# A change to a kernel

A Trainium2 kernel in raw Bass. Each change is traced through the code before it is run; then its result is given, and at the end why.

## The inputs

From the reference program:

~~~python
D_MODEL = 1024
BATCH = 1
SEQ = 512
DEPTH = 1
GRID_W = 64
CTX_LEN = 256
NA_HEADS = 8
NA_HEAD_DIM = 64
NA_WIDTH = NA_HEADS * NA_HEAD_DIM
NA_KH = 8
NA_KW = 16
NA_QB_W = 16
NA_KB_W = NA_QB_W + NA_KW
NA_NCB = GRID_W // NA_QB_W
HG_HEADS = 4
HG_DK = 128
HG_WIDTH = HG_HEADS * HG_DK
HG_CHUNK = 64
MIX_WIDTH = NA_WIDTH + HG_WIDTH
IN_COLS = 3 * NA_WIDTH + 5 * HG_WIDTH
PEER_HEADS = 8
PEER_NKEYS = 128
PEER_EXPERTS = PEER_NKEYS * PEER_NKEYS
PEER_TOPK = 16
PEER_DQ = 256
PEER_BLOCK = 128
N_MOD = 6
EPS = 1e-6
DEPTH_2 = 2
BLOCK = 128
RET_HEADS = 4
RET_DIM = 128
SB_HEADS = 8
SB_DIM = 64
DIFF_HEADS = 8
DIFF_DIM = 64
REL_BUCKETS = 32
REL_MAX_DIST = 128
D_FF = 2816
CONV_W = 3
ALPHA = (2 * DEPTH_2) ** 0.25
BETA = (8 * DEPTH_2) ** -0.25
LN_EPS = 1e-5
ROPE_BASE = 10000.0
RET_W = RET_HEADS * RET_DIM
SB_W = SB_HEADS * SB_DIM
EVEN_IN = 4 * RET_W + 3 * SB_W
EVEN_SPLITS = [RET_W, 2 * RET_W, 3 * RET_W, 4 * RET_W, 4 * RET_W + SB_W, 4 * RET_W + 2 * SB_W]
def setup_inputs(seed=0):
    out = dict(first_inputs(seed))
    for name, value in second_inputs(seed + 1).items():
        if name != "x":
            out[name + "_2"] = value
    return out
def setup_inputs(seed=0):
    import zlib
    import numpy as np
    out = dict(_drawn_inputs(seed))
    spreads = {}
    factors = {'b_mod': 4.555,
     'norm1': 4.495,
     'norm2': 13.128,
     'na_rpb': 8.0,
     'hg_lb': 4.556,
     'hg_norm': 5.717,
     'lam_q1_2': 8.0,
     'lam_k1_2': 8.0,
     'lam_q2_2': 42.44,
     'lam_k2_2': 33.528,
     'subln_g_2': 27.516,
     'conv_b_2': 6.339}
    for name, (base, spread) in spreads.items():
        noise = np.random.default_rng([zlib.crc32(name.encode()), seed]).standard_normal(out[name].shape)
        drawn = base * np.exp(spread * noise) if base else spread * noise
        out[name] = jnp.asarray(drawn.astype(out[name].dtype))
    for name, factor in factors.items():
        out[name] = (out[name] * factor).astype(out[name].dtype)
    return out
~~~

## The kernel

This version passes the check below. Parts that the changes do not touch are left out, as marked.

~~~python
from contextlib import ExitStack
import concourse.bass as bass
import numpy as np
from concourse import mybir
F32 = mybir.dt.float32
F32R = mybir.dt.float32r
U32 = mybir.dt.uint32
U8 = mybir.dt.uint8
ALU = mybir.AluOpType
ACT = mybir.ActivationFunctionType
AX = mybir.AxisListType
P = 128
D = 1024
KT = D // P
S = 512
C = 256
GRID_W, ROWS = 64, 8
NA_HEADS, NA_KH, NA_KW, QB, KB = 8, 8, 16, 16, 32
NCB = GRID_W // QB
KC0 = [min(max(QB * b - NA_KW // 2, 0), GRID_W - KB) for b in range(NCB)]
DR, DC = 2 * NA_KH - 1, 2 * NA_KW - 1
BIAS_W = KB + QB
HG_HEADS, HG_UNIT = 4, 128
PEER_HEADS, NKEYS, TOPK = 8, 128, 16
SLOTS = PEER_HEADS * TOPK
TT = S // P
RET_HEADS, SB_HEADS, DIFF_HEADS = 4, 8, 8
D_FF = 2816
FT = D_FF // P
DEPTH_2 = 2
ALPHA = (2 * DEPTH_2) ** 0.25
LAM_INIT = 0.8 - 0.6 * float(np.exp(-0.3 * 1))
EPS, LN_EPS = 1e-6, 1e-5
MASKED = -1e30
LN_MIN = 2.0 ** -63
LN_EXP, SILU = "natural_log_exp_and_others", "silu_and_others"
BLK = 8
NSLOT = 4
NROW = 8
PARTS = [(0, 16 * a, 16 * b) for a, b in ((0, 1), (1, 2), (2, 4), (4, 8))] + [(j, 0, SLOTS) for j in range(1, TT)]
EXP_AT = [0, 4, 16, 36, 94, 184, 312]
EARLY, EARLY_IN_WQ, EARLY_FROM = 24, 20, 5
COPY_ROWS = 256
COPIES = 2 * NKEYS * NKEYS // COPY_ROWS
POOL_COPIES = NA_HEADS // 2 * NCB + 12
SECTIONS = [("mod1", 16), ("q", 4), ("k", 4), ("v", 4), ("hq", 4), ("zf", 4), ("zb", 4), ("i", 4), ("g", 4),
# ... lines 47 to 50 left out
FIRST, NCHUNK = {}, 0
# ... lines 52 to 65 left out
WHOLE = [(FIRST[_name], dict(SECTIONS)[_name]) for _name in ("mod1", "mod2", "mod3")]
def nth_split(c):
    return c - sum(n for first, n in WHOLE if first < c)
# ... lines 69 to 73 left out
NORM_FROM = {name: KT * j for j, name in enumerate(("h1", "hc", "h2", "x2", "x3", "x4", "x5", "out"))}
PARAMS = [("norm1", KT), ("norm2", KT), ("norm_f", KT), ("b_mod", 48), ("hg_lb", 16), ("hg_norm", HG_HEADS),
# ... lines 76 to 78 left out
PCOL, NPAR = {}, 0
# ... lines 80 to 82 left out
def build(nc, t):
    ctx = ExitStack()
    place = {}
    with ctx:
        def sb(name, shape, dt=F32):
            x = ctx.enter_context(nc.sbuf_tensor(name, shape, dt))
            n = int(np.prod(shape[1:])) * (1 if dt == U8 else 4)
            place[name] = (nc.sbuf_base - n, list(shape))
            return x
        def over(name, dt, shape=None, column=0):
            offset, whole = place[name]
            return nc.alloc_sbuf_tensor_at(f"{name}_{'r' if dt == F32R else 'f'}{column}", shape or whole, dt,
                                           offset=offset + 4 * column)
        def sem(name):
            return ctx.enter_context(nc.semaphore(name))
        RING = sb("RING", [P, NSLOT, BLK * P])
        RHI = sb("RHI", [P, NSLOT, BLK * P], F32R)
        XL, XC = sb("XL", [P, KT, S]), sb("XC", [P, KT, C])
        HL, HC = sb("HL", [P, KT, S]), sb("HC", [P, KT, C])
        AR = sb("AR", [P, 30720])
        PAR = sb("PAR", [P, NPAR])
        IDN, ONES = sb("IDN", [P, P]), sb("ONES", [P, P])
        IDN_R = sb("IDN_R", [P, P], F32R)
        MOD = sb("MOD", [P, 48, 2])
        CS = sb("CS", [P, 2 * KT + 30])
        A1, A2 = sb("A1", [P, KT, 2]), sb("A2", [P, KT])
        STAT = sb("STAT", [P, S])
        SMALL = sb("SMALL", [P, 256])
        RLO, HL_R, HC_R, XC_R = (over(n, F32R) for n in ("RING", "HL", "HC", "XC"))
        RHI_F = over("RHI", F32)
        PS = ctx.enter_context(nc.psum_tensor("PS", [P, 8 * 512], F32))
        PEER_UV = nc.dram_tensor("peer_uv", (NKEYS * NKEYS, 2 * D), F32, kind="Internal").ap()
        def bank(b, a=0, n=512):
            return PS[:, b * 512 + a:b * 512 + a + n]
        def ar(a, n):
            return AR[:, a:a + n]
        def par(name):
            a, n = PCOL[name]
            return PAR[:, a:a + n]
        s_in = sem("inputs_landed")
        w_landed = [sem(f"chunk_landed{j}") for j in range(NSLOT)]
        chunk_used = sem("chunk_used")
        phase = sem("phase_done")
        dve_step, act_step, pool_step = sem("vector_step"), sem("scalar_step"), sem("gpsimd_step")
        w_high, w_split = sem("chunk_high_parts"), sem("chunk_split")
        x_split = sem("activations_split")
        norm_out = sem("norm_out")
        s_out = sem("output_written")
        def barrier(eng, n):
            eng.drain().then_inc(phase, 1)
            eng.wait_ge(phase, 4 * n)
        def passing(eng, n):
            eng.drain().then_inc(phase, 1)
        class Steps:
            def __init__(self, eng, s):
                self.eng, self.s, self.n = eng, s, 0
            def done(self, ins):
                ins.then_inc(self.s, 1)
                self.n += 1
            def wait(self):
                self.eng.wait_ge(self.s, self.n)
        def weights(pe, c):
            pe.wait_ge(w_landed[c % NSLOT], 16 * (c // NSLOT + 1))
        def part(ring, c, a, n):
            return ring[:, c % NSLOT, a:a + n]
        def three_passes(out, stationary, moving, pe, start, stop):
            (sh, sl), (mh, ml) = stationary, moving
            pe.matmul(out, sh, mh, start=start, stop=False)
            pe.matmul(out, sh, ml, start=False, stop=False)
            return pe.matmul(out, sl, mh, start=False, stop=stop)
        QT = ar(0, 2048).rearrange("p (a b) -> p a b", a=4)
        KL = ar(2048, 2048).rearrange("p (a b) -> p a b", a=4)
        KC = ar(4096, 1024).rearrange("p (a b) -> p a b", a=4)
        V = ar(5120, 5120).rearrange("p (a b) -> p a b", a=10)
        HQ = ar(10240, 2048)
        Z = [ar(12288, 3072), ar(15360, 3072)]
        IV = ar(18432, 3072).rearrange("p (a b) -> p a b", a=6)
        G = ar(21504, 2048).rearrange("p (a b) -> p a b", a=4)
        VW = ar(12288, 4096).rearrange("p (a b) -> p a b", a=4)
        VC = ar(16384, 1024).rearrange("p (a b) -> p a b", a=4)
        MIX = ar(23552, 4096).rearrange("p (a b) -> p a b", a=8)
        EW = ar(27648, 3072)
        SQ = ar(0, 6144)
        def parts_at(a, n=KT):
            return over("AR", F32R, [P, n, S], a)
        over_mix = parts_at(23552)
        H1S, HCS, H2S = (over_mix, HL_R), (XC_R, HC_R), (parts_at(8192), parts_at(12288))
        MIXS, X2S, X4S = (parts_at(8192), over_mix), (over_mix, HL_R), (parts_at(16384), parts_at(20480))
        XFS = (parts_at(22528), parts_at(26624))
        FACTS = (parts_at(0, FT), parts_at(FT * S, FT))
        SB_CONST = over("AR", F32R, [P, 3, P])
        SBW = 1280
        SBS = [[over("AR", F32R, [P, SBW], 512 + SBW * (2 * j + x)) for x in range(2)] for j in range(2)]
        STRIPS = [[over(n, F32R, [P, 4, S], a) for n, a in x] for x in ((("XC", 0), ("HC", 0)),
                                                                        (("AR", 12288), ("AR", 14336)))]
        FULL = ar(FT * S, FT * S).rearrange("p (a b) -> p a b", a=FT)
        def rotary(eng, steps, src, dst, tmp):
            x1, x2 = (src.rearrange("p (n x) s -> p x n s", x=2)[:, x] for x in range(2))
            y1, y2 = (dst.rearrange("p (n x) s -> p x n s", x=2)[:, x] for x in range(2))
            cos, sin = (c.unsqueeze(1).to_broadcast([P, 2, S]) for c in (COS, SIN))
            ta, tb = (tmp[:, 1024 * j:1024 * j + 1024].rearrange("p (n s) -> p n s", n=2) for j in range(2))
            for y, c1, c2, op in ((y1, cos, sin, ALU.subtract), (y2, sin, cos, ALU.add)):
                eng.tensor_tensor(ta, x1, c1, ALU.mult)
                steps.done(eng.tensor_tensor(tb, x2, c2, ALU.mult))
                steps.wait()
                steps.done(eng.tensor_tensor(y, ta, tb, op))
                steps.wait()
        def unit(d, j, h):
            n = [4, 5, 0, 1, 2, 3][j] if d == 0 else [5, 4, 3, 2, 1, 0][j]
            return (TT * h + n if n < TT else 4 * TT + 2 * h + n - TT), n
        def slot(d, j):
            return (TT - 1 if d == 0 else 0) if j == 0 else unit(d, j + 1, 0)[1]
        HLF, HCF, XCF = (x[:].rearrange("p k s -> p (k s)") for x in (HL, HC, XC))
        BT = EW.rearrange("p (h k m) -> p h k m", h=NA_HEADS, k=NA_KH)
        HM = HLF[:, 3072:3584].bitcast(U8)
        MROWS = [ar(8192, 512), EW[:, 2048:2560], STAT[:]]
        def row_of(x, n):
            return x[32 * (n % 4):32 * (n % 4) + 32, P * (n % 16 // 4):P * (n % 16 // 4) + P]
        def turned_rows(b):
            return bank(b).rearrange("p (n x) -> p n x", x=32)[:, :, 0:2]
        NP_ = [HLF[:, 512 * j:512 * j + 512] for j in range(4)]
        NPT = [HLF[:, 2048 + 512 * j:2560 + 512 * j] for j in range(2)]
        NBM = [HCF[:, 256 * j:256 * j + 256] for j in range(4)]
        NA_STEPS = NA_HEADS // 2 * NCB
        HALVES = [slice(0, 64), slice(64, P)]
        NEGMAX, ROWSUM, ROWINV = (SMALL[:, 32 * j:32 * j + 32] for j in range(3))
        B = HLF[:, 0:3072]
        QE, AT, QK = [ar(0, 2048), ar(2048, 2048)], [ar(4096, 2048), ar(6144, 2048)], ar(8192, 2048)
        SS = [x.rearrange("p (h n v) -> p h n v", h=HG_HEADS, n=TT) for x in (XCF, HCF)]
        EB = [SMALL[:, 128 + 24 * d:152 + 24 * d] for d in range(2)]
        HG_BLOCKS = (4, 5, 0, 1, 2, 3)
        LB, OML = SMALL[:, 176:184], SMALL[:, 184:192]
        HT = ar(0, 4096).rearrange("p (a b) -> p a b", a=TT)
        KEYS = ar(4096, 2048).rearrange("p (a b) -> p a b", a=16)
        Q2 = ar(6144, 2048).rearrange("p (a b) -> p a b", a=4)
        SCALL = ar(16384, 2048 * TT).rearrange("p (t a b) -> p t a b", t=TT, a=16)
        SC = [SCALL[:, j] for j in range(TT)]
        SC2 = ar(24576, 2048).rearrange("p (a b) -> p a b", a=16)
        V16 = ar(26624, 256).rearrange("p (a b) -> p a b", a=16)
        I16 = ar(26880, 256).bitcast(U32).rearrange("p (a b) -> p a b", a=16)
        I16F = ar(27136, 256)
        TOP = ar(27392, 128).rearrange("p (a b) -> p a b", a=8)
        POS, POSH, POSL = (ar(27520 + 128 * j, 128).bitcast(U32) for j in range(3))
        POSHF, POSLF, SEL1, SEL2, EXPV = (ar(27904 + 128 * j, 128) for j in range(5))
        SUMV = ar(28544, 8)
        IDX = XCF[:, 0:512].bitcast(U32)
        GATE, RAW, GA = XCF[:, 512:1024], XCF[:, 1024:1536], XCF[:, 1536:2048]
        ROWS_UV = [ar(4096 + 2 * D * j, 2 * D) for j in range(6)] + [
            RHI_F[:, 2 * j:2 * j + 2, :].rearrange("p a b -> p (a b)") for j in range(2)]
        SC2_FIRST = HCF[:, 0:1024].rearrange("p (a b) -> p a b", a=8)
        WEIGHT = HCF[:, 1152:1664]
        EARLY_ROWS = [ar(28672, 2 * D), ar(24576, 2 * D), HLF[:, 0:2 * D], HLF[:, 2 * D:4 * D]]
        NEARLY = len(EARLY_ROWS)
        NSCALED = 6
        SCALED = [ar(28672 + D * j, D) for j in range(2)] + [HLF[:, D * j:D * j + D] for j in range(4)]
        four = lambda a: ar(a, 2048).rearrange("p (a b) -> p a b", a=4)
        RQ, RK, RG, SBQ, SBK, RV, SV, RQR, RKR = (four(2048 * j) for j in range(9))
        COS, SIN = ar(18432, 512), ar(18944, 512)
        DECAY = four(19456)
        PAST, NPAST, NTRI, NONE = (ar(21504 + 128 * j, 128) for j in range(4))
        SDEC = NP_
        RO = EW[:, 0:2048].rearrange("p (a b) -> p a b", a=4)
        RSQ = HLF[:, 0:2048].rearrange("p (a b) -> p a b", a=4)
        RST = HLF[:, 2048:4096].rearrange("p (a b) -> p a b", a=4)
        SBL, SBP = [HLF[:, 0:SBW], EW[:, 0:SBW]], [HLF[:, SBW:2 * SBW], EW[:, SBW:2 * SBW]]
        SBA = [HLF[:, 2 * SBW:3 * SBW], ar(14336, SBW), ar(14336 + SBW, SBW)]
        SBQ_TURNED, SBK_TURNED = (x.rearrange("p (a b) -> p a b", a=4) for x in (XCF, HCF))
        RT_BANKS = [(0, 1), (2, 7)]
        eight = lambda a: ar(a, 4096).rearrange("p (a b) -> p a b", a=8)
        DQL, DKL = over("AR", F32R, [P, KT, S], 0), over("AR", F32R, [P, KT, S], 4096)
        DK, STRIP = eight(4096), eight(12288)
        DQH = over("AR", F32R, [P, KT, S], 24576)
        DKH = [over("AR", F32R, [P, S], 28672 + S * h)[:] for h in range(4)] + [
            over("HL", F32R, [P, S], 3072 + S * h)[:] for h in range(2)] + [
            over("AR", F32R, [P, S], 16384 + S * h)[:] for h in (6, 7)]
        DLATE = 6
        MIX3S = parts_at(16384), parts_at(20480)
        DO = eight(20480)
        DV = ar(8192, 4096).rearrange("p (a b) -> p a b", a=TT)
        DP = [[x[:, a + 512 * r:a + 512 * r + 512] for r in range(2)] for x, a in ((HLF, 0), (HLF, 1024), (AR, 16384))]
        DWT = [HLF[:, 2048 + 512 * j:2560 + 512 * j] for j in range(2)]
        DNM, DRS, DRI = SMALL[:, 0:64], SMALL[:, 64:128], SMALL[:, 128:192]
        LAMS, NLAM, SUBG = SMALL[:, 192:198], SMALL[:, 198:199], SMALL[:, 199:200]
        DSS = DROOT = SMALL[:, 200:232]
        DJUNK = [STAT[:, P * j:P * j + P] for j in range(TT)]
        DBY_POOL = 7
        s_bt, s_hm, masks_ready = sem("bias_table_landed"), sem("level_masks_landed"), sem("level_masks_ready")
        s_keys, s_even, s_strip = sem("keys_landed"), sem("even_tables_landed"), sem("strips_landed")
        cs_ready, mod_ready = sem("silu_c_ready"), sem("modulation_ready")
        mod_rows, mod_turned = sem("modulation_rows"), sem("modulation_turned")
        par_in, cs_filled = sem("parameters_landed"), sem("silu_c_filled")
        ctx_sq, ctx_sum, ctx_root, ctx_scaled = sem("ctx_sq"), sem("ctx_sum"), sem("ctx_root"), sem("ctx_scaled")
        n1 = {"use": 0, **{k: sem(f"n1_{k}") for k in ("sq", "sum", "root", "scaled")}}
        rms_sems = {k: sem(f"rms_{k}") for k in ("res", "sq", "sum", "root", "scaled")}
        n2, nf = ({"use": j, **rms_sems} for j in range(2))
        ln_sems = {k: sem(f"ln_{k}") for k in ("res", "sq", "sum", "root", "scaled", "mean", "dev")}
        ln = [{"use": j, **ln_sems} for j in range(4)]
        def after(eng, s, key, n, per):
            eng.wait_ge(s[key], s["use"] * per + n)
        v_turned, eye_ready = sem("v_turned"), sem("eye_ready")
        proj = [sem(f"proj{j}_evacuated") for j in range(3)]
        na = {k: sem(f"na_{k}") for k in ("bias", "s", "max", "exp", "p", "t", "pt", "av", "o", "inv")}
        lb_ready = sem("lower_bound_ready")
        hg_sems = {k: sem(f"hg_{k}") for k in ("f", "lf", "ready", "qe", "at", "d", "e", "qk", "a", "p", "kd", "kt",
                                               "kz", "u")}
        hg = [{"use": d, **hg_sems} for d in range(2)]
        ho = {k: sem(f"ho_{k}") for k in ("o", "sq", "sum", "root")}
        wq_evac, ht_full, ht_evac = sem("wq_evacuated"), sem("ht_full"), sem("ht_evacuated")
        pk_s, pk_sc, pk_top, pk_exp, pk_idx = (sem(f"pk_{k}") for k in ("s", "sc", "top", "exp", "idx"))
        uv_copied, uv_copied_late = sem("peer_uv_copied"), sem("peer_uv_copied_late")
        row_landed = [sem(f"row_landed{j}") for j in range(NROW)]
        early_landed = [sem(f"early_row_landed{j}") for j in range(NEARLY)]
        dotted = sem("rows_dotted")
        gelu, weight_ready, gate_ready = sem("gelu"), sem("weight_ready"), sem("gate_ready")
        row_scaled, scaled_used = sem("row_scaled"), sem("scaled_row_used")
        tile_added = sem("tile_added")
        strip_split = sem("strips_split")
        sb_turned = sem("stick_breaking_halves_turned")
        rt = {k: sem(f"rt_{k}") for k in ("s", "d", "av", "o", "sum", "dev", "sq", "var", "root")}
        sb_const = sem("sb_constants_ready")
        st = {k: sem(f"sb_{k}") for k in ("z", "l", "read", "sp", "w", "a", "o", "ev")}
        up_sems = {k: sem(f"up_{k}") for k in ("c", "half", "evac", "sg", "full", "high", "act", "down")}
        up = [{"use": l, **up_sems} for l in range(2)]
        df = {k: sem(f"df_{k}") for k in ("lam", "lams", "lame", "late", "s", "max", "exp", "w", "t", "wt", "av", "o",
                                          "squares", "root", "scaled", "scaled_last", "turned")}
        dv_evac = sem("dv_evacuated")
        def copy_rows(eng, i, done):
            rows, x = slice(COPY_ROWS * (i // 2), COPY_ROWS * (i // 2 + 1)), i % 2
            eng.dma_start(PEER_UV[rows, D * x:D * x + D], t[("peer_u", "peer_v")[x]][rows]).then_inc(done, 16)
        def row(n):
            return EARLY_ROWS[n % NEARLY] if n < EARLY else ROWS_UV[n % NROW]
        def row_signal(n):
            if n < EARLY:
                return early_landed[n % NEARLY], 16 * (n // NEARLY + 1)
            return row_landed[n % NROW], 16 * ((n - EARLY) // NROW + 1)
        def scaled_row(n):
            return row(n)[:, D:2 * D] if n < EARLY else SCALED[n % NSCALED]
        def sum_bank(tt, k):
            return bank(4 - 2 * (tt % 2) + k // 4, P * (k % 4), P)
        nc_block = ctx.enter_context(nc.Block())
        @nc_block.sync
        def _(sp):
            sp.dma_start(PAR[:], t["par"]).then_inc(par_in, 16)
            sp.dma_start(XL[:], t["xl"]).then_inc(s_in, 16)
            sp.dma_start(XC[:], t["xc"]).then_inc(s_in, 16)
            sp.dma_start(IDN[:], t["ident"]).then_inc(s_in, 16)
            sp.dma_start(ONES[:], t["ones"]).then_inc(s_in, 16)
            for c in range(FIRST["rq"]):
                if c >= NSLOT:
                    sp.wait_ge(chunk_used, c - NSLOT + 1)
                sp.dma_start(RING[:, c % NSLOT, :], t["wstream"][c]).then_inc(w_landed[c % NSLOT], 16)
                for i in COPIES_AFTER.get(c, ()):
                    copy_rows(sp, i, uv_copied)
            with sp.Fori(FIRST["rq"] // NSLOT, NCHUNK // NSLOT) as g:
                for j in range(NSLOT):
                    sp.wait_ge(chunk_used, g * NSLOT + (j - NSLOT + 1))
                    sp.dma_start(RING[:, j, :], t["wstream"][g * NSLOT + j]).then_inc(w_landed[j], 16)
            sp.wait_ge(phase, 4 * 17)
            sp.dma_start(t["out"], XL[:]).then_inc(s_out, 16)
            sp.wait_ge(s_out, 16)
        @nc_block.gpsimd
        def _(pool):
            steps = Steps(pool, pool_step)
            late = iter(range(COPIES - POOL_COPIES, COPIES))
            barrier(pool, 1)
            pool.dma_start(BT, t["na_bias"]).then_inc(s_bt, 16)
            barrier(pool, 2)
            pool.dma_start(XCF, t["level_masks"]).then_inc(s_hm, 16)
            pool.wait_ge(s_bt, 16)
            for i in range(2 * NA_STEPS):
                pair, b = divmod(i // 2, NCB)
                h = 2 * pair + i % 2
                off = QB * b - KC0[b]
                if i >= 4:
                    pool.wait_ge(na["s"], i - 3)
                if i % 2 == 0:
                    copy_rows(pool, next(late), uv_copied_late)
                if i % 8 == 3:
                    copy_rows(pool, next(late), uv_copied_late)
                pool.tensor_tensor(NBM[i % 4].rearrange("p (k j) -> p k j", k=NA_KH), BT[:, h, :, QB - off:QB - off + KB],
                                   par("na_mask")[:, KB * b:KB * b + KB].unsqueeze(1).to_broadcast([P, NA_KH, KB]),
                                   ALU.add).then_inc(na["bias"], 1)
            pool.wait_ge(s_hm, 16)
            pool.tensor_copy(HM, XCF).then_inc(masks_ready, 1)
            pool.memset(MROWS[2], 0.0).then_inc(phase, 1)
            pool.wait_ge(phase, 4 * 3)
            for d in range(2):
                s = hg[d]
                pool.memset(AT[d], 0.0).then_inc(s["at"], 1)
                after(pool, s, "ready", 1, 1)
                for y in range(14):
                    m, half = 1 << (y // 2), y % 2
                    if y >= 2:
                        after(pool, s, "qk", y - 1, 14)
                    bv = B[:, 1024 * half:1024 * half + 1024].rearrange("p (n m) -> p n m", m=2 * m)
                    ev = EW[:, 1024 * half:1024 * half + 1024].rearrange("p (n m) -> p n m", m=2 * m)
                    lo, hi = slice(0, m), slice(m, 2 * m)
                    n = 512 // m
                    qs, ks, ref = (hi, lo, bv[:, :, m - 1:m]) if d == 0 else (lo, hi, bv[:, :, m:m + 1])
                    ref = ref.to_broadcast([P, n, m])
                    pool.tensor_tensor(ev[:, :, qs], bv[:, :, qs], ref, ALU.subtract)
                    pool.tensor_tensor(ev[:, :, ks], ref, bv[:, :, ks], ALU.subtract).then_inc(s["d"], 1)
                bu, last = B.rearrange("p (u s) -> p u s", u=24), (P - 1 if d == 0 else 0)
                eu = EW.rearrange("p (u s) -> p u s", u=24)
                for n, b in enumerate(HG_BLOCKS):
                    if n in (2, 4):
                        after(pool, s, "qk", 13 if n == 2 else 14, 14)
                    u = slice(4 * b, 4 * b + 4)
                    pool.tensor_tensor(eu[:, u], bu[:, u, last:last + 1].to_broadcast([P, 4, P]), bu[:, u],
                                       ALU.subtract).then_inc(s["d"], 1)
                barrier(pool, 4 + d)
            for _ in range(4):
                copy_rows(pool, next(late), uv_copied_late)
            barrier(pool, 6)
            pool.dma_start(KEYS, t["keys"]).then_inc(s_keys, 16)
            passing(pool, 7)
            pool.wait_ge(chunk_used, FIRST["out"] + KT)
            for i in late:
                copy_rows(pool, i, uv_copied_late)
            pool.wait_ge(uv_copied, 16 * (COPIES - POOL_COPIES))
            pool.wait_ge(uv_copied_late, 16 * POOL_COPIES)
            for i, (tt, lo, hi) in enumerate(PARTS):
                pool.wait_ge(pk_idx, i + 1)
                for j in range(lo, hi):
                    n = SLOTS * tt + j
                    if n == 2:
                        pool.wait_ge(ht_full, 2 * TT)
                    if n == EARLY:
                        pool.wait_ge(chunk_used, FIRST["wq"] + 16)
                        pool.wait_ge(pk_s, 16)
                    if NEARLY <= n < EARLY:
                        pool.wait_ge(scaled_used, n - NEARLY + 1)
                    if n >= EARLY + NROW:
                        pool.wait_ge(row_scaled, n - NROW + 1)
                    pool.indirect_dma_start(row(n), None, PEER_UV,
                                            bass.IndirectOffsetOnAxis(ap=IDX[:, n:n + 1], axis=0)
                                            ).then_inc(row_signal(n)[0], 16)
            barrier(pool, 8)
            for dst, name in ((COS, "cos"), (SIN, "sin"), (ar(19456, 2048), "decay"), (ar(21504, 512), "sb_masks")):
                pool.dma_start(dst, t[name]).then_inc(s_even, 16)
            barrier(pool, 9)
            pool.wait_ge(proj[1], 8)
            pool.wait_ge(s_even, 64)
            rotary(pool, steps, RK, RKR, HCF)
            barrier(pool, 10)
            for src, turned in ((SBQ, SBQ_TURNED), (SBK, SBK_TURNED)):
                for r, to in zip(HALVES, HALVES[::-1]):
                    pool.dma_start(turned[to], src[r]).then_inc(sb_turned, 16)
            for n in range(11, 15):
                barrier(pool, n)
            pool.dma_start(STRIP, t["strips"]).then_inc(s_strip, 16)
            barrier(pool, 15)
            for h in range(DBY_POOL):
                pool.wait_ge(df["root"], h + 1)
                for ib in range(TT):
                    o = DO[:, h, P * ib:P * ib + P]
                    ins = pool.tensor_scalar(o, o, DROOT[:, TT * h + ib:TT * h + ib + 1], None, ALU.mult)
                ins.then_inc(df["scaled"], 1)
            for n in range(16, 18):
                barrier(pool, n)
        @nc_block.tensor
        def _(pe):
            def split(name, k):
                pe.wait_ge(x_split, SPLIT_FROM[name] + k + 1)
            def parts(c, k):
                return part(RHI, c, P * k, P), part(RLO, c, P * k, P)
            def tile(xs, k, cols=slice(None)):
                return [x[:, k, cols] for x in xs]
            def tiles(c, n, xs, name, to, free, base=0, xs2=None, to2=None, follow=None, lead=None, lag=2):
                together = 3 if base == 0 else 0
                if together:
                    pe.wait_ge(w_split, nth_split(c + together - 1) + 1)
                for k in range(KT if together else 0):
                    if lead is not None:
                        lead(k)
                    split(name, k)
                    for i in range(together):
                        mm = three_passes(to(i), parts(c + i, k), tile(xs, k), pe, k == 0, k == KT - 1)
                        if k == KT - 1:
                            mm.then_inc(chunk_used, 1)
                if together and follow is not None:
                    for i in range(together - lag):
                        follow(i)
                for i in range(together, n):
                    pe.wait_ge(w_split, nth_split(c + i) + 1)
                    b = base + i
                    if b >= 3:
                        if isinstance(free, dict):
                            after(pe, free, "res", b - 2, KT)
                        else:
                            pe.wait_ge(free, b - 2)
                    for k in range(KT):
                        mm = three_passes(to(b), parts(c + i, k), tile(xs, k), pe, k == 0, k == KT - 1)
                    if xs2 is not None:
                        for k in range(KT):
                            mm = three_passes(to2(b), parts(c + i, k), tile(xs2, k), pe, k == 0, k == KT - 1)
                    mm.then_inc(chunk_used, 1)
                    if follow is not None and i >= 2:
                        follow(i - lag)
                if follow is not None:
                    for i in range(n - lag, n):
                        follow(i)
                return base + n
            def token_tiles(c, stationary, first, free, base):
                if free is not None:
                    pe.wait_ge(free, base)
                for j in range(4):
                    pe.wait_ge(w_split, nth_split(c + j) + 1)
                    for i, (xs, cols) in enumerate(stationary):
                        for x in range(2):
                            k = 2 * j + x
                            w = [part(ring, c + j, 512 * x, 512) for ring in (RHI, RLO)]
                            mm = three_passes(bank(first + i), tile(xs, k, cols), w, pe, k == 0, k == KT - 1)
                    mm.then_inc(chunk_used, 1)
                return base + len(stationary)
            def token_columns(n):
                return slice(P * n, P * n + P)
            def total(b, src, ready, n=S, piece=None):
                for k in range(KT):
                    if piece is not None:
                        pe.wait_ge(ready, piece * (k + 1))
                    mm = pe.matmul(bank(b, 0, n), ONES[:], src[:, k, :], start=(k == 0), stop=(k == KT - 1))
                return mm
            squares = ar(0, 4096).rearrange("p (k s) -> p k s", k=KT)
            def add_up(b, x, k, s, ready, total):
                after(pe, s, ready, k + 1, KT)
                mm = pe.matmul(bank(b), ONES[:], x[:, k, :], start=(k == 0), stop=(k == KT - 1))
                if k == KT - 1:
                    mm.then_inc(s[total], 1)
            def rms(s):
                return lambda k: add_up(6, squares, k, s, "sq", "sum")
            def mean(s):
                return lambda k: add_up(6, XL, k, s, "res", "mean")
            def variance(s):
                for k in range(KT):
                    add_up(7, squares, k, s, "sq", "sum")
            def modulation(c, which, b):
                for i in which:
                    weights(pe, c + i)
                for k in range(KT):
                    for i in which:
                        mm = pe.matmul(row_of(bank(b), i), CS[:, 2 * k:2 * k + 32], part(RING, c + i, P * k, P),
                                       start=(k == 0), stop=(k == KT - 1), skip_group_check=True)
                mm.then_inc(chunk_used, len(which))
            def turn_rows(n, b):
                pe.wait_ge(mod_rows, n + 1)
                for j in range(4):
                    mm = pe.transpose(bank(b, P * j, P), MROWS[n][:, P * j:P * j + P], IDN[:])
                mm.then_inc(mod_turned, 1)
            main, side = (lambda i: bank(i % 3)), (lambda i: bank(3 + i % 3, 0, C))
            eyes = IDN_R[:].unsqueeze(1).to_broadcast([P, 4, P])
            def keep_clock(b, n):
                for _ in range(n):
                    pe.matmul(bank(b), IDN_R[:], eyes, start=True, stop=True)
            pe.wait_ge(cs_filled, 1)
            pe.wait_ge(cs_ready, 1)
            for i in range(0, 16, 2):
                modulation(FIRST["mod1"], (i, i + 1), 7)
                if i == 2:
                    pe.wait_ge(s_in, 64)
                    pe.wait_ge(n1["sq"], 1)
                    total(0, SQ[:, 0:4096].rearrange("p (k s) -> p k s", k=KT), None).then_inc(n1["sum"], 1)
                if i == 4:
                    pe.wait_ge(ctx_sq, 1)
                    total(1, SQ[:, 4096:6144].rearrange("p (k s) -> p k s", k=KT), None, C).then_inc(ctx_sum, 1)
            turn_rows(0, 6)
            passing(pe, 1)
            pe.wait_ge(eye_ready, 1)
            keep_clock(5, 16)
            free = proj[0]
            b = tiles(FIRST["q"], 4, H1S, "h1", main, free)
            for k in range(KT):
                split("hc", k)
            for name in ("k", "v"):
                b = tiles(FIRST[name], 4, H1S, "h1", main, free, b, HCS, side)
            b = tiles(FIRST["hq"], 4, H1S, "h1", main, free, b)
            pe.wait_ge(free, b - 4)
            for i in range(10):
                pe.wait_ge(free, b - 2)
                src, n = (VW, i) if i < 8 else (VC, i - 8)
                for a in range(4):
                    mm = pe.transpose(bank(b % 3, P * a, P), src[:, a, token_columns(n)], IDN[:])
                mm.then_inc(v_turned, 1)
                b += 1
            for name in ("zf", "zb"):
                b = tiles(FIRST[name], 4, H1S, "h1", main, free, b, HCS, side)
            b = token_tiles(FIRST["i"], [(H1S, token_columns(n)) for n in range(4)]
                            + [(HCS, token_columns(n)) for n in range(2)], 0, free, b)
            pe.wait_ge(free, b)
            tiles(FIRST["g"], 4, H1S, "h1", main, free, b)
            keep_clock(7, 8)
            barrier(pe, 2)
            def na_scores(t):
                pair, b = divmod(t, NCB)
                pe.wait_ge(na["bias"], 2 * t + 2)
                if t >= 2:
                    pe.wait_ge(na["exp"], 2 * t - 2)
                for x, r in enumerate(HALVES):
                    pe.matmul(bank(2 * (t % 2) + x, 256, 256), QT[r, pair, P * b:P * b + P], KC[r, pair, :],
                              start=True, stop=True)
                for x, r in enumerate(HALVES):
                    win = KL[r, pair, :].rearrange("p (r w) -> p r w", r=ROWS)[:, :, KC0[b]:KC0[b] + KB]
                    pe.matmul(bank(2 * (t % 2) + x, 0, 256), QT[r, pair, P * b:P * b + P], win, start=True, stop=False)
                for x in range(2):
                    pe.matmul(bank(2 * (t % 2) + x, 0, 256), IDN[:], NBM[(2 * t + x) % 4], start=False,
                              stop=True).then_inc(na["s"], 1)
            def na_turn(t):
                for x in range(2):
                    pe.wait_ge(na["p"], 2 * t + x + 1)
                    if t >= 1:
                        pe.wait_ge(na["pt"], 2 * t + x - 1)
                    for j in range(4):
                        mm = pe.transpose(bank(4 + x, P * j, P), NP_[(2 * t + x) % 4][:, P * j:P * j + P], IDN[:])
                    mm.then_inc(na["t"], 1)
            def na_values(t):
                pair, b = divmod(t, NCB)
                pe.wait_ge(na["pt"], 2 * t + 2)
                if t >= 2:
                    pe.wait_ge(na["o"], t - 1)
                for j, w in enumerate((2 * b, 2 * b + 1, 8, 9)):
                    for x, r in enumerate(HALVES):
                        mm = pe.matmul(bank(6 + t % 2, 0, P)[r, :], V[:, w, 64 * (2 * pair + x):64 * (2 * pair + x) + 64],
                                       NPT[x][:, P * j:P * j + P], start=(j == 0), stop=(j == 3), skip_group_check=True)
                mm.then_inc(na["av"], 1)
            na_scores(0)
            keep_clock(7, 6)
            for t in range(NA_STEPS + 2):
                if t + 1 < NA_STEPS:
                    na_scores(t + 1)
                if t >= 2:
                    na_values(t - 2)
                if 1 <= t <= NA_STEPS:
                    na_turn(t - 1)
            barrier(pe, 3)
            made = iter(range(32))
            def modulate(n):
                for _ in range(n):
                    i = next(made)
                    modulation(FIRST["mod2"], [i], 6 + i // 16)
# ... lines 622 to 677 left out
            def turn_tokens(i):
                tt, half = divmod(i, 2)
                if i >= 3:
                    pe.wait_ge(ht_evac, i - 2)
                for j in range(4):
                    mm = pe.transpose(bank(3 + i % 3, P * j, P), HL[:, 4 * half + j, P * tt:P * tt + P], IDN[:])
                mm.then_inc(ht_full, 1)
# ... lines 685 to 699 left out
            def add_slot(n):
                tt, j = divmod(n, SLOTS)
                if n == 0:
                    pe.wait_ge(ht_evac, 2 * TT)
                pe.wait_ge(row_scaled, n + 1)
                for k in range(KT):
                    mm = pe.matmul(sum_bank(tt, k), scaled_row(n)[:, P * k:P * k + P], IDN[:],
                                   start=(j == 0 and k % 4 == 0), stop=(j == SLOTS - 1), is_transpose=True,
                                   skip_group_check=True)
                mm.then_inc(scaled_used, 1)
# ... lines 710 to 727 left out
            def rt_scores(t):
                pair, j = divmod(t, TT)
                if t >= 2:
                    pe.wait_ge(rt["d"], 2 * t - 2)
                for x in range(2):
                    a = 2 * pair + x
                    for y, r in enumerate(HALVES):
                        mm = pe.matmul(bank(RT_BANKS[t % 2][y], 0, S - P * j), RKR[r, a, P * j:P * j + P],
                                       RQR[r, a, P * j:S], start=(x == 0), stop=(x == 1))
                        if x == 1:
                            mm.then_inc(rt["s"], 1)
            def rt_values(t):
                pair, j = divmod(t, TT)
                for y in range(2):
                    h = 2 * pair + y
                    pe.wait_ge(rt["d"], 2 * t + y + 1)
                    if j == 0 and pair == 1:
                        pe.wait_ge(rt["o"], y + 1)
                    pe.matmul(bank(3 + y, P * j, S - P * j), RV[:, j, P * h:P * h + P],
                              SDEC[(2 * t + y) % 4][:, 0:S - P * j], start=(j == 0), stop=(j == TT - 1),
                              skip_group_check=True).then_inc(rt["av"], 1)
# ... lines 749 to 769 left out
                def score(j, k, q, r, bb, at, cols, start):
                    return pe.matmul(bank(bb, at, cols.stop - cols.start), k[r, a, P * j:P * j + P], q[r, a, cols],
                                     start=start, stop=True, skip_group_check=True)
                def diagonal(j):
                    score(j, SBK_TURNED, SBQ_TURNED, other, b, P * j, slice(P * j, P * j + P), j == 0)
# ... lines 775 to 786 left out
                def add(bb, at, n, lhs, a):
                    for x in SBS[h % 2]:
                        mm = pe.matmul(bank(b + bb, at, n), lhs, x[:, a:a + n], start=False, stop=True,
                                       skip_group_check=True)
                    return mm
# ... lines 792 to 865 left out
            def weights_up(pe, u, c0, g, j):
                pe.wait_ge(w_split, g * BLK + (nth_split(c0 + j) + 1))
                pe.wait_ge(u["evac"], g * BLK + (2 * FT * u["use"] + j + 1))
                for k in range(KT):
                    mm = three_passes(bank(j % 4), parts(c0 + j, k), tile(XFS, k), pe, k == 0, k == KT - 1)
                mm.then_inc(chunk_used, 1)
# ... lines 872 to 904 left out
            def df_turn(i):
                pe.wait_ge(df["w"], i + 1)
                if i >= 2:
                    pe.wait_ge(df["wt"], i - 1)
                for j in range(i % TT + 1):
                    mm = pe.transpose(bank(4 + i % 2, P * j, P), DP[i % 3][0][:, P * j:P * j + P], IDN[:])
                mm.then_inc(df["t"], 1)
# ... lines 912 to 954 left out
        def _(act):
            steps = Steps(act, act_step)
            def chunk(c):
                act.wait_ge(chunk_used, c + 1)
            def root(out, src, scale, eps):
                steps.done(act.activation(out, src, ACT.Ln, scale=scale, bias=par(eps)))
                steps.wait()
                return act.activation(out, out, ACT.Exp, scale=-0.5)
            def rms(s, gain, shift, to):
                act.preload_act_table_set(LN_EXP)
                for k in range(KT):
                    after(act, s, "res", k + 1, KT)
                    act.activation(ar(S * k, S), XL[:, k, :], ACT.Square).then_inc(s["sq"], 1)
                after(act, s, "sum", 1, 1)
                root(STAT[:], bank(6), 1.0 / D, "eps").then_inc(s["root"], 1)
                scale(s, gain, shift, to)
            def scale(s, gain, shift, to):
                for k in range(KT):
                    after(act, s, "scaled", k + 1, KT)
                    act.activation(to[:, k, :], HL[:, k, :], ACT.Identity, scale=gain(k), bias=shift(k)).then_inc(norm_out, 1)
            def layer_norm(s, g, b):
                act.preload_act_table_set(LN_EXP)
                for k in range(KT):
                    after(act, s, "dev", k + 1, KT)
                    act.activation(ar(S * k, S), HL[:, k, :], ACT.Square).then_inc(s["sq"], 1)
                after(act, s, "sum", 1, 1)
                root(STAT[:], bank(7), 1.0 / D, "ln_eps").then_inc(s["root"], 1)
                scale(s, lambda k: g[:, k:k + 1], lambda k: b[:, k:k + 1], XL)
            def evacuate_rows(n, c, b):
                chunk(c + 15)
                act.activation(MROWS[n], bank(b), ACT.Copy).then_inc(mod_rows, 1)
# ... lines 986 to 1005 left out
            def done(ins):
                ins.then_inc(free, 1)
# ... lines 1008 to 1104 left out
            def top_exp(i):
                lo, hi = PARTS[i][1:]
                act.wait_ge(pk_top, i + 1)
                act.activation(EXPV[:, lo:hi], EXPV[:, lo:hi], ACT.Exp).then_inc(pk_exp, 1)
            def scores_out(q):
                for i in range(2 * q, 2 * q + 2) if q < TT else ():
                    tt, half = divmod(i, 2)
                    act.wait_ge(ht_full, i + 1)
                    act.activation(HT[:, tt, 512 * half:512 * half + 512], bank(3 + i % 3), ACT.Copy).then_inc(ht_evac, 1)
                act.wait_ge(pk_s, q + 1)
                act.activation(SCALL[:, :, q, :], bank(6 + q % 2).rearrange("p (t b) -> p t b", t=TT),
                               ACT.Copy).then_inc(pk_sc, 1)
            def scale_pair(n):
                if n in EXP_AT[1:]:
                    top_exp(EXP_AT.index(n))
                for i, (tt, lo, hi) in enumerate(PARTS):
                    if n == SLOTS * tt + lo:
                        act.wait_ge(gate_ready, i + 1)
                act.wait_ge(dotted, n + 2)
                act.activation(GA[:, n:n + 2], RAW[:, n:n + 2], ACT.Gelu).then_inc(gelu, 1)
                act.wait_ge(gelu, n // 2 + 1)
# ... lines 1126 to 1128 left out
                for x in range(2):
                    act.wait_ge(weight_ready, n + x + 1)
                    if EARLY <= n < EARLY + NSCALED:
                        act.wait_ge(scaled_used, EARLY if x or n > EARLY else EARLY - 1)
                    elif n >= EARLY:
                        act.wait_ge(scaled_used, n + x - NSCALED + 1)
                    act.activation(scaled_row(n + x), row(n + x)[:, D:2 * D], ACT.Copy,
# ... lines 1136 to 1180 left out
            def sb_exp(h):
                act.wait_ge(st["w"], h + 1)
                if h >= 3:
                    act.wait_ge(st["o"], (h - 1) // 2)
                act.activation(SBA[h % 3][:, 0:512], bank(3 * (h % 2)), ACT.Exp)
                act.activation(tail(SBA[h % 3]), wide(3 * (h % 2) + 1), ACT.Exp).then_inc(st["a"], 1)
# ... lines 1187 to 1201 left out
            def ln_params(name, l):
                a = PCOL[name][0] + KT * l
                return PAR[:, a:a + KT]
# ... lines 1205 to 1207 left out
                def pair(g, j):
                    for x in (2 * j, 2 * j + 1):
                        act.wait_ge(chunk_used, g * BLK + (c0 + x + 1))
                        if x == 2 * j:
                            act.wait_ge(u["act"], g * 4 + (FT * l + j + 1))
                        act.activation(HL[:, x, :], bank(x % 4), ACT.Identity,
                                       scale=PAR[:, bass.ds(g * BLK + (cw + 2 * 2 * FT + x), 1)],
                                       bias=PAR[:, bass.ds(g * BLK + (cb + x), 1)]).then_inc(u["c"], 1)
                    act.wait_ge(u["evac"], g * BLK + (2 * FT * l + 4 + x + 1))
                    act.activation(HL[:, x, :], HL[:, x, :], ACT.Silu).then_inc(u["sg"], 1)
# ... lines 1218 to 1238 left out
            def head_root(h):
                act.wait_ge(df["squares"], TT * (h + 1))
                root(DROOT[:, TT * h:TT * h + TT], DSS[:, TT * h:TT * h + TT], 1.0 / P, "ln_eps").then_inc(df["root"], 1)
# ... lines 1242 to 1272 left out
        def _(dve):
            steps = Steps(dve, dve_step)
            def split_chunk(c, g=0, per=0):
                hi, lo, x = (r[:, c % NSLOT, :] for r in (RHI, RLO, RING))
                n = nth_split(c)
                dve.wait_ge(w_landed[c % NSLOT], g * (16 * per // NSLOT) + 16 * (c // NSLOT + 1))
                dve.tensor_copy(hi, x).then_inc(w_high, 1)
                dve.wait_ge(w_high, g * per + (n + 1))
                dve.tensor_tensor(lo, x, hi.bitcast(F32), ALU.subtract).then_inc(w_split, 1)
            ahead = NSLOT - 1
            def first_chunks(name):
                for c in range(ahead):
                    split_chunk(FIRST[name] + c)
            def chunks(name, done=0):
                for c in range(done, dict(SECTIONS)[name]):
                    split_chunk(FIRST[name] + c)
            def split_tile(x, hi, lo, to, n=1):
                steps.done(dve.tensor_copy(hi, x))
                steps.wait()
                dve.tensor_tensor(lo, x, hi.bitcast(F32), ALU.subtract).then_inc(to, n)
            def split_norm(name, k, x, parts):
                dve.wait_ge(norm_out, NORM_FROM[name] + k + 1)
                split_tile(x[:, k, :], parts[0][:, k, :], parts[1][:, k, :], x_split)
            def split_mix(*which):
                for k in which or range(KT):
                    split_tile(MIX[:, k, :], MIXS[0][:, k, :], MIXS[1][:, k, :], x_split)
            def finish(s, src, name, x, parts):
                after(dve, s, "root", 1, 1)
                for k in range(KT + 2):
                    if k < KT:
                        dve.tensor_tensor(HL[:, k, :], src[:, k, :], STAT[:], ALU.mult).then_inc(s["scaled"], 1)
                    if k >= 2 and name is not None:
                        split_norm(name, k - 2, x, parts)
            def normed(s, name, x, parts):
                finish(s, XL, name, x, parts)
            def layer_norm(s, early, name, x, parts):
                after(dve, s, "mean", 1, 1)
                for k in range(KT):
                    dve.scalar_tensor_tensor(HL[:, k, :], bank(6), -1.0 / D, XL[:, k, :], ALU.mult,
                                             ALU.add).then_inc(s["dev"], 1)
                early()
                finish(s, HL, name, x, parts)
# ... lines 1315 to 1324 left out
            def add_bias(n, b):
                a = 16 * n
                dve.wait_ge(mod_turned, n + 1)
                return dve.tensor_tensor(MOD[:, a:a + 16, :], turned_rows(b),
                                         par("b_mod")[:, a:a + 16].unsqueeze(2).to_broadcast([P, 16, 2]), ALU.add)
# ... lines 1330 to 1392 left out
                def take(x):
                    lv, a = x // 2, 1024 * (x % 2)
                    after(dve, s, "a", x + 1, 16)
                    mask = HM[:, (8 * d + lv) * P:(8 * d + lv + 1) * P].unsqueeze(1).to_broadcast([P, 8, P])
                    dve.copy_predicated(AT[d][:, a:a + 1024].rearrange("p (u t) -> p u t", u=8), mask,
                                        PS[:, a:a + 1024].rearrange("p (u t) -> p u t", u=8)).then_inc(s["p"], 1)
# ... lines 1399 to 1454 left out
            def dots(k):
                for n in range(dots_made[0], dots_made[0] + k):
                    dve.wait_ge(*row_signal(n))
                    u = row(n)[:, 0:D]
                    dve.scalar_tensor_tensor(u, u, 1.0, HT[:, n // SLOTS, :], ALU.mult, ALU.mult,
                                             accum_out=RAW[:, n:n + 1]).then_inc(dotted, 1)
                dots_made[0] += k
            def dots_to(n):
                dots(max(n - dots_made[0], 0))
# ... lines 1464 to 1557 left out
            def nothing(k):
                pass
            def up_to(n):
                return lambda k: dots(max(min(k, n - dots_made[0]), 0))
# ... lines 1562 to 1579 left out
            def add_tile(tt, done):
                dve.wait_ge(scaled_used, SLOTS * (tt + 1))
                for k in range(KT):
                    x = XL[:, k, P * tt:P * tt + P]
                    ins = dve.scalar_tensor_tensor(x, sum_bank(tt, k), MOD[:, 40 + k, 0:1], x,
                                                   ALU.mult, ALU.add)
                    done(k, ins)
            def whole_tile(k, ins):
                if k == KT - 1:
                    ins.then_inc(tile_added, 1)
            for tt in range(TT):
                if tt + 1 < TT:
                    if tt == 0:
                        dve.wait_ge(scaled_used, EARLY)
                    first_keys(tt + 1, range(16), dots)
                    if tt >= 1:
# ... lines 1596 to 1635 left out
            def sb_out(p):
                dve.wait_ge(st["o"], p + 1)
                dve.tensor_copy(MIX[:, 4 + p, :], bank(6 + p % 2)).then_inc(st["ev"], 1)
# ... lines 1639 to 1655 left out
            def residual(s, c, n_chunks, split, tile_end, ready, *norm):
                for k in range(KT):
                    while split < min(tile_end(k) + ahead + 1, n_chunks):
                        split_chunk(c + split)
                        split += 1
                    ready(k)
                    dve.scalar_tensor_tensor(XL[:, k, :], XL[:, k, :], ALPHA, bank(k % 3), ALU.mult, ALU.add
                                             ).then_inc(s["res"], 1)
                layer_norm(s, *norm)
            def mix_out(name, s, *norm):
                c = FIRST[name]
                residual(s, c, KT, ahead, lambda k: k, lambda k: dve.wait_ge(chunk_used, c + k + 1), *norm)
# ... lines 1668 to 1692 left out
                def ready(k):
                    last = FT * k + FT - 1
                    if last % BLK == BLK - 1:
                        dve.wait_ge(chunk_used, FIRST[f"down{l}"] + last // BLK + 1)
                    else:
                        tiles = [(FT * n + FT - 1) % BLK != BLK - 1 for n in range(KT)]
                        after(dve, u, "down", sum(tiles[:k + 1]), sum(tiles))
# ... lines 1700 to 1777 left out
def feature_chunks(w):
    return w.reshape(KT, P, -1, P).transpose(2, 1, 0, 3).reshape(-1, P, BLK * P)
def token_chunks(w):
    return w.reshape(4, 2, P, 512).transpose(0, 2, 1, 3).reshape(4, P, BLK * P)
def down_chunks(w):
    blocks = w.reshape(FT, P, KT, P).transpose(2, 0, 1, 3).reshape(FT, BLK, P, P)
    return blocks.transpose(0, 2, 1, 3).reshape(FT, P, BLK * P)
def columns(v):
    return np.moveaxis(v.reshape(-1, P), 1, 0)
def constants():
# ... lines 1788 to 1809 left out
    t["cos"], t["sin"] = (np.tile(g(ang).astype(f), (2, 1)) for g in (np.cos, np.sin))
# ... lines 1811 to 1823 left out
def layout(a):
# ... lines 1825 to 1850 left out
    params = {"norm1": columns(a["norm1"]), "norm2": columns(a["norm2"]), "norm_f": columns(a["norm_f"]),
# ... lines 1852 to 1858 left out
              "iota": np.tile(np.arange(TOPK, dtype=np.float32), (P, 1)), "na_mask": k["na_mask"]}
# ... lines 1860 to 1871 left out
def kernel(**inputs):
    import concourse.bacc as bacc
    from concourse.bass_utils import run_bass_kernel_spmd
    nc = bacc.Bacc("TRN2", target_bir_lowering=False, num_devices=1)
    arrays, t = {}, {}
    for name, a in layout({k: np.asarray(v) for k, v in inputs.items()}).items():
        arrays[f"in_{name}"] = np.ascontiguousarray(a)
        t[name] = nc.dram_tensor(f"in_{name}", a.shape, mybir.dt.from_np(a.dtype), kind="ExternalInput").ap()
    t["out"] = nc.dram_tensor("out_x", (P, KT, S), F32, kind="ExternalOutput").ap()
    build(nc, t)
    r = run_bass_kernel_spmd(nc, [arrays], core_ids=[0])
    return r.results[0]["out_x"].transpose(2, 1, 0).reshape(1, S, D)
~~~

## The check

Each version is built for the chip and then run in the instruction-level simulator with its race detector on. The run must end, and the outputs must be finite and agree with the reference within bounds. A version can fail by a data race, a semaphore race, a deadlock, NaN or inf, wrong values, a read of memory that it has not written, or a refusal by the build. The simulator fills memory that was never written with NaN and refuses most reads of bytes that still belong to an earlier tile.

## Change 1, to the kernel above

~~~diff
--- before.py
+++ after.py
@@ -291,7 +291,6 @@
         pk_s, pk_sc, pk_top, pk_exp, pk_idx = (sem(f"pk_{k}") for k in ("s", "sc", "top", "exp", "idx"))
         uv_copied, uv_copied_late = sem("peer_uv_copied"), sem("peer_uv_copied_late")
         row_landed = [sem(f"row_landed{j}") for j in range(NROW)]
-        early_landed = [sem(f"early_row_landed{j}") for j in range(NEARLY)]
         dotted = sem("rows_dotted")
         gelu, weight_ready, gate_ready = sem("gelu"), sem("weight_ready"), sem("gate_ready")
         row_scaled, scaled_used = sem("row_scaled"), sem("scaled_row_used")
@@ -312,9 +311,7 @@
         def row(n):
             return EARLY_ROWS[n % NEARLY] if n < EARLY else ROWS_UV[n % NROW]
         def row_signal(n):
-            if n < EARLY:
-                return early_landed[n % NEARLY], 16 * (n // NEARLY + 1)
-            return row_landed[n % NROW], 16 * ((n - EARLY) // NROW + 1)
+            return row_landed[n % NROW], 16 * (n // NROW + 1)
         def scaled_row(n):
             return row(n)[:, D:2 * D] if n < EARLY else SCALED[n % NSCALED]
         def sum_bank(tt, k):
@@ -412,6 +409,8 @@
                         pool.wait_ge(pk_s, 16)
                     if NEARLY <= n < EARLY:
                         pool.wait_ge(scaled_used, n - NEARLY + 1)
+                    if EARLY <= n < EARLY + NROW:
+                        pool.wait_ge(dotted, n - NROW + 1)
                     if n >= EARLY + NROW:
                         pool.wait_ge(row_scaled, n - NROW + 1)
                     pool.indirect_dma_start(row(n), None, PEER_UV,
~~~

### Trace

1. The diff, hunk by hunk.
 - Hunk 1 removes the four semaphores `early_landed[0..3]`.
 - Hunk 2 makes `row_signal(n)` return `row_landed[n % 8]` with threshold `16 * (n // 8 + 1)` for every n in 0..511. `row(n)` is not edited, so slots 0..23 still use four buffers and later slots use eight.
 - Hunk 3 adds on gpsimd, for n = 24..31, a wait `dotted >= n - 7`, ahead of the gather.

2. Names first. `row_signal` is called by the gather's `then_inc(row_signal(n)[0], 16)` and by `dve.wait_ge(*row_signal(n))` in `dots`. No printed line still names `early_landed`. `scale_pair` is partly left out and is not guessed at; its printed lines use `dotted`, `gate_ready`, `gelu`, `weight_ready` and `scaled_used`.

3. Thresholds. Each gather adds 16.
 - Semaphore 0 is used by n = 0, 8, 16, 24, 32, ..., 504. The thresholds are 16, 32, 48, 64, 80, ..., 1024.
 - Semaphore 7 is used by n = 7, 15, 23, 31, ..., 511, ending at 1024 as well.
 - The join works: three early uses per semaphore (48), and n = 24 asks for 64. Under the old formula n = 24 asked for 16, and no printed line keeps that base.
 - Is 1024 too large a count? `uv_copied` already reaches 16 * (128 - 28) = 1600, and the kernel waits on that value.

4. Can two gathers in flight share a semaphore? The Trainium skill's DMA page warns that two DMAs on one semaphore can together fill the count of the first before it has landed. So gather n must be issued only after gather n - 8 was seen complete.
 - n = 0..7: each is the first use of its semaphore.
 - n = 8: `pool.wait_ge(scaled_used, n - NEARLY + 1)` waits for 5, so PE has used slots 0..4. PE waited on `row_scaled`, the printed scaling path waits on `dotted`, and DVE's dot of slot 0 came after its wait for 16 on semaphore 0.
 - n = 16: `scaled_used >= 13` covers slot 12, hence slot 8.
 - n = 23: `scaled_used >= 20` covers slot 19, hence slot 15.
 These close.

5. The crossing, n = 24..31. The early wait has ended here, and `row_scaled` starts only at n = 32. Without another wait, gather 24 could share semaphore 0 with gather 16. The added line gives n = 24: `dotted >= 17`, which is dots 0..16; n = 27: 20, dots 0..19; n = 31: 24, dots 0..23. Each includes dot n - 8. DVE executes dots in rising n, one increment each, and dot n - 8 is behind its own landed wait. The order is supplied exactly, with no off-by-one.

6. From n = 32, `row_scaled >= n - 7`: n = 32 asks for 25, slot 24 scaled; n = 511 asks for 504, slot 503 scaled. Scaling slot n - 8 follows its dot, which follows its landed wait. The chain continues to the last gather.

7. Does the new wait deadlock? At n = 24 gpsimd needs dots through 16; at n = 31, dots through 23. Those need only gathers 0..23, already issued on the same queue. `dots_made[0]` only rises, so DVE cannot block on row 24 or later before completing dot 23. Could ACT block on a late row while DVE needs ACT? `scale_pair(24)` waits for `dotted >= 26`; ACT reaching it does not withhold any earlier pair. The DVE wait `scaled_used, EARLY` needs slots 0..23 scaled and added, with `scale_pair(22)` asking for dotted 24; gathers 24 and up are not in that chain. `pk_idx` 2 is already awaited at n = 16, and the third at n = 32 comes from DVE, which never waits on gpsimd for anything but rows at that point. No cycle appears.

8. Buffer reuse. Early buffers: gather 4 writes `EARLY_ROWS[0]` after `scaled_used >= 1`, where PE has finished with slot 0's scaled half, written in place. That wait stays. First `ROWS_UV` use at n = 24 still waits for `chunk_used, FIRST["wq"] + 16` and `pk_s, 16`, protecting KEYS, Q2 and the RHI slots. The `n == 2` wait on `ht_full` for the HL rows stays too. Does a DVE dot still read the right gather? Dot 4 waits on semaphore 4 at 16, incremented only by gather 4, which writes buffer 0: correct although buffer and semaphore indices differ.

9. The semaphore `dotted` gets a new waiter only. Its printed increments come from one in-order engine, and gpsimd can wait on it. No operand, shape or space changes.

10. Weighing. The riskiest new access is gather 24's increment on `row_landed[0]` beside the wait for gather 16; `pool.wait_ge(dotted, n - NROW + 1)` closes it. No fault was found, and the forecast is that the version passes. The remainder of doubt lies in left-out lines.

Verdict before the run: it passes the check (chance of passing: 93 in 100).

### Result

The version passed the check. It also gave the right result on a Trainium2 chip.

## Why change 1 passed

A near version failed with a semaphore race:

~~~text
SemaphoreRace: Pool (I-769) increments semaphore 195:row_landed4 from 48 to 64 and is not ordered after DVE (I-21748)'s wait for it >= 48, which can be met by Pool (I-740) (incremented it to 48) and also by this update: on hardware the wait may pass after either.
~~~

From that version to this one:

~~~diff
--- before.py
+++ after.py
@@ -410,4 +410,6 @@
                     if NEARLY <= n < EARLY:
                         pool.wait_ge(scaled_used, n - NEARLY + 1)
+                    if EARLY <= n < EARLY + NROW:
+                        pool.wait_ge(dotted, n - NROW + 1)
                     if n >= EARLY + NROW:
                         pool.wait_ge(row_scaled, n - NROW + 1)
~~~

`row_signal` now gives early and later gathers the same eight semaphores. The rule comes from the message and the skill's DMA page: a semaphore may not be raised by a second DMA that is ordered neither after the wait for the first nor after the increments which that wait counts.

The weak place is the crossing at slot 24. Up to slot 23, `pool.wait_ge(scaled_used, n - NEARLY + 1)` orders gather n after dot n - 8. At slot 23 it asks for 20, so slots 0 to 19 are used, and the printed `act.wait_ge(dotted, n + 2)` puts their dots before that. Gathers 24 to 27, which share semaphores with 16 to 19, inherit that order. Gathers 28 to 31 do not.

The near version stops there. `row_landed4` going from 48 to 64 is gather 28, and the wait for 48 is dot 20. Nothing tied the two. The added `pool.wait_ge(dotted, n - NROW + 1)` asks for 21 at slot 28, dots 0 to 20, and for 24 at slot 31. Each dot stands behind `dve.wait_ge(*row_signal(n))`. From slot 32, `row_scaled` carries the order.

In the kernel before the change, separate `early_landed` semaphores kept the two groups apart. The near version on a chip: not run.

The trace in hindsight. The forecast was right. Step 5 decided it: dots 0 to n - 8 precede gathers 24 to 31.

Step 5 is false in "Without another wait, gather 24 could share semaphore 0 with gather 16": the wait at slot 23, `scaled_used` >= 20, already covers dots 16 to 19. The first exposed gather is 28, as the message shows. Step 10 is false in "The riskiest new access is gather 24's increment": it is gather 28's, on `row_landed[4]`.

Steps 4 and 6 rest partly on the left-out increment of `row_scaled`. Step 7 rests on unprinted DVE code for "never waits on gpsimd for anything but rows"; the pass settles that this run does not deadlock.

To carry over. When two groups of DMAs are merged onto one set of semaphores, check at the crossing that each gather is issued after the wait on the previous use of its semaphore, or after the increments which that wait counts, counting what earlier waits on the same queue already cover.
